# A change to a kernel

A Trainium2 kernel in Tile. Each change is traced through the code before it is run; then its result is given, and at the end why.

## The inputs

From the reference program:

~~~python
D_MODEL = 1024
BATCH = 1
SEQ = 1024
DEPTH = 1
MEM_LEN = 256
POOL_WIDTH = 512
POOL_GROUPS = 4
POOL_GROUP_DIM = POOL_WIDTH // POOL_GROUPS
POOL_WINDOWS = (2, 4, 8, 16)
MEM_HEADS = 4
MEM_HEAD_DIM = 128
MEM_WIDTH = MEM_HEADS * MEM_HEAD_DIM
RWKV_HEAD_DIM = 64
RWKV_WIDTH = D_MODEL
RWKV_HEADS = RWKV_WIDTH // RWKV_HEAD_DIM
DECAY_LORA = 64
ICLR_LORA = 64
VRES_LORA = 32
GATE_LORA = 128
RWKV_COLS = 3 * RWKV_WIDTH + DECAY_LORA + ICLR_LORA + GATE_LORA
N_BRANCH = 3
OFF_Q = POOL_WIDTH
OFF_RWKV = OFF_Q + MEM_WIDTH
OFF_GATE = OFF_RWKV + RWKV_COLS
IN_COLS = OFF_GATE + N_BRANCH * D_MODEL
D_FF = 2816
CONV_WIDTH = 3
NORM_EPS = 1e-6
LNX_EPS = 64e-5
L2_EPS = 1e-12
kernel_name = "hybrid_pool_rwkv7_memxattn_convffn"
~~~

The reference program's inputs, by name, type and shape:

~~~text
x: float32 [1, 1024, 1024]
mem: float32 [1, 256, 1024]
mem_norm: float32 [1024]
norm_mix_pre: float32 [1, 1024]
norm_mix_post: float32 [1, 1024]
w_in: float32 [1, 1024, 7424]
mu_shift: float32 [1, 3328]
pool_w: float32 [1, 4, 128, 128]
pool_b: float32 [1, 512]
pool_scale: float32 [1, 512]
w_proj_pool: float32 [1, 512, 1024]
w_mem_kv: float32 [1, 1024, 1024]
w_proj_mem: float32 [1, 512, 1024]
w0: float32 [1, 1024]
w_up_decay: float32 [1, 64, 1024]
a0: float32 [1, 1024]
w_up_a: float32 [1, 64, 1024]
w_up_g: float32 [1, 128, 1024]
k_k: float32 [1, 1024]
k_a: float32 [1, 1024]
r_k: float32 [1, 16, 64]
ln_x_w: float32 [1, 1024]
ln_x_b: float32 [1, 1024]
v0: float32 [0, 1024]
w_down_v: float32 [0, 1024, 32]
w_up_v: float32 [0, 32, 1024]
w_proj_rwkv: float32 [1, 1024, 1024]
gate_b: float32 [1, 3, 1024]
w_o: float32 [1, 1024, 1024]
norm_ffn_pre: float32 [1, 1024]
norm_ffn_post: float32 [1, 1024]
w_ffn_up: float32 [1, 1024, 5632]
conv_w: float32 [1, 3, 5632]
conv_b: float32 [1, 5632]
w_ffn_down: float32 [1, 2816, 1024]
~~~

## The kernel

This version passes the check below. Parts that the changes do not touch are left out, as marked.

~~~python
import math
from functools import partial
from contextlib import ExitStack
import concourse.bass as bass
import concourse.tile as tile
from concourse import mybir
from concourse._compat import with_exitstack
F32 = mybir.dt.float32
FR = mybir.dt.float32r
AF = mybir.ActivationFunctionType
ALU = mybir.AluOpType
AX = mybir.AxisListType
PSUM = bass.MemoryType.PSUM
DRAM = bass.MemoryType.DRAM
P = 128
T = 1024
D = 1024
KC = D // P
C = 64
NCH = T // C
# ... lines 21 to 26 left out
HK = NF // 2
# ... lines 28 to 38 left out
def trunk_kernel(ctx: ExitStack, tc: tile.TileContext, xT, memT, pvec, w_in, w_kv, w_upd, w_upg,
                 w_pool, w_ppool, w_pmem, w_prwkv, w_o, w_fup, w_fdn, out):
    nc = tc.nc
    V, A, G, PE, SP = nc.vector, nc.scalar, nc.gpsimd, nc.tensor, nc.sync
    const = ctx.enter_context(tc.tile_pool(name="const", bufs=1))
    wp = ctx.enter_context(tc.tile_pool(name="wp", bufs=1))
    psg = ctx.enter_context(tc.tile_pool(name="psg", bufs=2, space=PSUM))
    psk = ctx.enter_context(tc.tile_pool(name="psk", bufs=1, space=PSUM))
    pss = ctx.enter_context(tc.tile_pool(name="pss", bufs=2, space=PSUM))
    psc = ctx.enter_context(tc.tile_pool(name="psc", bufs=1, space=PSUM))
    dram = ctx.enter_context(tc.tile_pool(name="dram", bufs=1, space=DRAM))
    def dtile(shape, name):
        return dram.tile(shape, F32, name=name, tag=name)
# ... lines 52 to 54 left out
    d_g = dtile([8, P, T], "d_g")
    d_bv = dtile([8, P, T], "d_bv")
# ... lines 57 to 66 left out
    def col(name, i):
        o, w = PV[name]
        return pv[:, o + i:o + i + 1]
# ... lines 70 to 75 left out
    bonesr = const.tile([P, P], FR, name="bonesr")
# ... lines 77 to 81 left out
    bones = bonesr.bitcast(F32)
    cent = const.tile([P, 64], F32, name="cent")
    mstrict = const.tile([P, 64], F32, name="mstrict")
# ... lines 85 to 88 left out
    for lo in (0, 64):
# ... lines 90 to 92 left out
        G.affine_select(mstrict[s], mstrict[s], pattern=[[1, 64]], compare_op=ALU.is_ge, fill=0.0,
                        base=-1, channel_multiplier=-1)
# ... lines 95 to 107 left out
    def split(src, hi, lo, lo_eng=None):
        A.copy(hi, src)
        return (lo_eng or V).tensor_tensor(lo, src, hi.bitcast(F32), op=ALU.subtract)
# ... lines 111 to 121 left out
        (V if lo_on_dve[0] else G).tensor_tensor(lo, src, hi.bitcast(F32), op=ALU.subtract)
# ... lines 123 to 131 left out
        ps = Ws()
        ps.c = c
# ... lines 134 to 136 left out
    def load_more(ps, ap, k0, n, kp):
# ... lines 138 to 142 left out
        lo = wp.tile([P, kp, P], FR, name="wlo", tag=f"wlo{ps.c}", bufs=4)
# ... lines 144 to 154 left out
        PE.matmul(ps, wh, xl, start=False, stop=False)
# ... lines 156 to 159 left out
            ps = psg.tile([P, 512], F32, name="psg", tag=f"g{getattr(ws, 'c', 0)}")[:, :width]
# ... lines 161 to 183 left out
    def rstd(dst, ps, eps_col, scale=1.0):
        act(dst, ps, AF.Ln, bias=eps[:, eps_col:eps_col + 1], scale=scale)
        act(dst, dst, AF.Exp, scale=-0.5)
    def later(i, ins, plain=False):
        tc.add_manual_dep(i if plain else i.ins, ins.name, nosync, reason="order")
    table(LN_EXP)
    rw_ctx = ExitStack()
    rw = rw_ctx.enter_context(tc.tile_pool(name="rw", bufs=1))
# ... lines 192 to 203 left out
    for t0, tn in HALVES:
# ... lines 205 to 211 left out
    def plain(t0, ws, sum_, amid=None):
        ts_ = slice(t0, t0 + 512)
        pj = [psg.tile([P, 512], F32, name="psg", tag=f"g{w.c}") for w in ws]
        for k in range(KC):
            x, hi = xr[k][:, ts_], hh[:, k, ts_]
            pool, tag = ((psc, "c"), (psk, "k"))[k % 2]
            sq = pool.tile([P, 512], F32, name="xsq", tag=tag) if k else sum_
# ... lines 219 to 232 left out
    def x_norm(t0, sum_):
        px = pss.tile([P, 512], F32, name="px", tag="s")
        later(PE.matmul(px, ones, sum_, start=True, stop=True), last_mm[0])
        rstd(xrs_[:, t0:t0 + 512], px, 0)
    late = [None]
    def normed(t0, behind=None, after=None):
        ts_ = slice(t0, t0 + 512)
        for k in range(KC):
            i = V.scalar_tensor_tensor(xr[k][:, ts_], xr[k][:, ts_], col("g_mix_pre", k), xrs_[:, ts_],
                                       op0=ALU.mult, op1=ALU.mult)
            if after is not None:
                later(i, after)
            hi = hh[:, k, ts_]
            i = A.copy(hi, xr[k][:, ts_])
            if behind:
                later(i, behind[2 * k + 1])
            V.tensor_tensor(hl[:, k, ts_], xr[k][:, ts_], hi.bitcast(F32), op=ALU.subtract)
    def scaled(ev, t0, ps):
        V.tensor_tensor(ps, ps, xrs_[:, t0:t0 + 512], op=ALU.mult)
        ev(t0, ps)
    def hrhs(t0):
        return lambda k: (hh[:, k, t0:t0 + 512], hl[:, k, t0:t0 + 512])
    def two_gemms(wss, rhs, late):
        pss_ = [psg.tile([P, 512], F32, name="psg", tag=f"g{ws.c}") for ws in wss]
        for ks in (range(late), range(late, KC)):
            for ws, ps in zip(wss, pss_):
# ... lines 259 to 261 left out
    def in_block(j, evac, c=0, log=None, behind=None):
        ws = load_w(w_in[j], KC, c=c)
        for t0, _ in HALVES:
            evac(t0, gemm(ws, hrhs(t0), log=log, behind=behind))
    last_shift = [None]
    def shifted(m, dst):
        zc = wp.tile([P, 1], F32, name="zc", tag="zc", bufs=8)
        def evac(t0, ps):
            d = dst[:, t0:t0 + 512]
            A.activation(d, ps, AF.Identity, scale=omu[:, m:m + 1])
            if t0 == 0:
                V.tensor_copy(zc, ps[:, 511:512])
            else:
                V.scalar_tensor_tensor(d[:, 0:1], zc, col("mu", m), d[:, 0:1], op0=ALU.mult,
                                       op1=ALU.add)
# ... lines 277 to 283 stand in the diff
            if bias is None:
# ... lines 285 to 291 stand in the diff
    ld = lr.tile([P, T], FR, name="ld", tag="ld")
    spare[0] = lr
    la = lr.tile([P, T], FR, name="la", tag="la")
    def up_tiles():
        return (wp.tile([P, 2, P], F32, name="uraw", tag="wraw0", bufs=3),
                wp.tile([P, 2, P], FR, name="uhi", tag="uhi", bufs=2),
                wp.tile([P, P], FR, name="ulo", tag="ulo", bufs=1))
    def load_up(ap):
        raw, hi, lo = up_tiles()
        raw, hi = raw[:, 0], hi[:, 0]
        SP.dma_start(raw, ap)
        split_w(raw, hi, lo)
        return hi, lo
    ulo2 = lr.tile([P, 2, P], FR, name="ulo2")
    G.memset(ulo2.bitcast(F32), 0.0)
    def load_up2(ap):
        raw, hi, _ = up_tiles()
        lo = ulo2
        SP.dma_start(raw, ap)
        G.tensor_scalar(hi, raw, 1.0, 0.0, op0=ALU.mult, op1=ALU.add)
        for e, q in enumerate((slice(0, 64), slice(64, 128))):
            G.tensor_tensor(lo[q, e], raw[q, e], hi[q, e].bitcast(F32), op=ALU.subtract)
        return hi, lo
    def start():
        u = rw.tile([P, T], F32, name="lu", tag="X02")
        gl = rw.tile([P, 4, T], FR, name="gl", tag="AR")
        gr = rw.tile([P, 2, T], F32, name="gr", tag="NT")
# ... lines 319 to 322 left out
        def kv_done(n, t0):
            x_norm(t0, sums[:, n])
            for ev, ps in zip(evs, made[n]):
                scaled(ev, t0, ps)
# ... lines 327 to 332 left out
        SP.dma_start(gr[:, 1], w_upg)
# ... lines 334 to 340 left out
        for t0, _ in HALVES:
            for n, (ev, ws) in enumerate(lo_):
                asked = partial(kv_done, 1, 512) if n == 0 and t0 == 0 else None
                scaled(ev, t0, gemm(ws, hrhs(t0), amid=asked))
# ... lines 345 to 348 left out
        for t0, _ in HALVES:
            for p in range(8):
                ps_ = slice(p * P, (p + 1) * P)
                ws = Ws([(gl[:, 2, ps_], gl[:, 3, ps_])])
                ws.c = 1
                spilled(d_g[p])(t0, gemm(ws, lambda k: (gl[:, 0, t0:t0 + 512], gl[:, 1, t0:t0 + 512])))
        normed(0, after=kv_first[0])
        normed(512, spills, gated[1])
        late[0] = spills[-1]
        act(u[0:64], u[0:64], AF.Tanh)
        later(phase[1][-1], spills[11], True)
        for q, o, l in ((slice(0, 64), slice(64, 128), ld), (slice(64, 128), slice(0, 64), la)):
            A.copy(l[q], u[q])
            V.tensor_tensor(l[o], u[q], l[q].bitcast(F32), op=ALU.subtract)
# ... lines 363 to 372 left out
    def square_sums(src, scale, sq, sp):
        for n, (t0, _) in enumerate(HALVES):
            s = slice(t0, t0 + 512)
            for d in (sp[:, 0, s], sq[:, s]):
                later(A.activation(d, src[:, s], AF.Square, scale=scale), late[0])
            V.tensor_tensor(sp[:, 1, s], sq[:, s], sp[:, 0, s].bitcast(F32), op=ALU.subtract)
        for n, (t0, _) in enumerate(HALVES):
            ps = pss.tile([P, 512], F32, name="phd", tag="s")
            PE.matmul(ps, bonesr, sp[:, 0, t0:t0 + 512], start=True, stop=False)
            PE.matmul(ps, bonesr, sp[:, 1, t0:t0 + 512], start=False, stop=True)
            yield slice(t0, t0 + 512), ps
    def rwkv_group(g, kv):
        tagA, tagB, tagC = ([f"X{i}{(2 * g + n) % 3}" for i in range(2)] for n in range(3))
        sp = rw.tile([P, 2, 2, T], FR, name="sp", tag="AR")
        tBN = [rw.tile([P, 2, T], F32, name=f"tBN{i}", tag=tagC[i]) for i in range(2)]
        tHV = rw.tile([P, 2, 2, T], F32, name="tHV", tag="HV")
        def c3(ap):
            return ap.rearrange("p (c s) -> p c s", s=C)
        BKs = [rw.tile([P, NCH, P], F32, name=f"BK{i}", tag=tagB[i]) for i in range(2)]
        def lengths():
            for i in range(2):
                for s, ps in square_sums(kv[i][:, 0], col("k_k", 2 * g + i), tHV[:, i, 1], sp[:, i]):
                    rstd(tHV[:, i, 1, s], ps, 1)
        if g:
            lengths()
            table(SIGMOID)
        for i in range(2):
            p = 2 * g + i
            uh, ul = load_up2(w_upd[p])
            for t0, _ in HALVES:
                s = slice(t0, t0 + 512)
                for e, l, dst, b in ((0, ld, tBN[i][:, 0, s], "w0"), (1, la, tHV[:, i, 0, s], "a0")):
                    ps = psg.tile([P, 512], F32, name="psu", tag="g0")
                    PE.matmul(ps, uh[:, e], l[:, s], start=True, stop=False)
                    PE.matmul(ps, ul[:, e], l[:, s], start=False, stop=True)
                    act(dst, ps, AF.Sigmoid, bias=col(b, p))
        table(LN_EXP)
        if g == 0:
            lengths()
        AR = rw.tile([P, 2, 3, T], F32, name="AR", tag="AR")
# ... lines 413 to 422 stand in the diff
            t2_, t3_ = tBN[i][:, 0], tBN[i][:, 1]
            t4_, t5_ = tHV[:, i, 0], tHV[:, i, 1]
            r_ = AR[:, i, 1]
            BK = BKs[i]
            V.scalar_tensor_tensor(t5_, t0_, col("k_k", p), t5_, op0=ALU.mult, op1=ALU.mult)
            for t0, _ in HALVES:
                s = slice(t0, t0 + 512)
# ... lines 430 to 432 left out
            V.tensor_copy(Dc[:, p], c3(t3_)[:, :, C - 1])
            in_block(8 + p, shifted(p, r_))
            dst = c3(AR[:, i, 0])
            V.scalar_tensor_tensor(dst[:, :, 1:], c3(t5_)[:, :, 1:], -1.0, c3(t3_)[:, :, :C - 1],
                                   op0=ALU.mult, op1=ALU.mult)
            V.tensor_scalar(dst[:, :, 0], c3(t5_)[:, :, 0], -1.0, None, op0=ALU.mult)
            A.copy(AR[64:128, i, 2], AR[64:128, i, 0])
            V.tensor_tensor(t5_, t5_, t4_, op=ALU.mult)
            V.tensor_tensor(BK[:, :, 0:64], c3(t5_), c3(t2_), op=ALU.mult)
            A.copy(BK[64:128, :, 64:128], BK[64:128, :, 0:64])
            A.activation(t4_, t4_, AF.Identity, scale=col("k_a", p), bias=oka[:, p:p + 1])
            V.tensor_tensor(t4_, t4_, t0_, op=ALU.mult)
            V.tensor_tensor(t2_, t4_, t2_, op=ALU.mult)
            A.copy(BK[0:64, :, 64:128], c3(t2_)[0:64])
            A.copy(BK[64:128, :, 0:64], c3(t2_)[64:128])
            V.scalar_tensor_tensor(t0_, r_, col("r_k", p), t4_, op0=ALU.mult, op1=ALU.mult)
            V.tensor_tensor(r_, r_, t3_, op=ALU.mult)
            vs.append(t1_)
        def bonus(i):
            t0_ = kv[i][:, 0]
            for t0, _ in HALVES:
                s = slice(t0, t0 + 512)
                ps = pss.tile([P, 512], F32, name="pbo", tag="s")
                PE.matmul(ps, bones, t0_[:, s], start=True, stop=True)
                V.tensor_tensor(t0_[:, s], vs[i][:, s], ps, op=ALU.mult)
            A.activation(t0_, t0_, AF.Identity, bias=col("ln_b", 2 * g + i))
            SP.dma_start(d_bv[2 * g + i], t0_)
        BK = BKs
        NT = rw.tile([P, 2, NCH, C], F32, name="NT", tag="NT")
        HV = rw.tile([P, 2, NCH, C], F32, name="HV", tag="HV")
        for i in range(2):
            for c0 in (0, 8):
                ps = pss.tile([P, 8, C], F32, name="pv", tag="s")
                for c in range(8):
                    tsl = slice((c0 + c) * C, (c0 + c + 1) * C)
                    PE.matmul(ps[64:128, c], vs[i][0:64, tsl], cent[0:64], start=True, stop=True)
                    PE.matmul(ps[0:64, c], vs[i][64:128, tsl], cent[64:128], start=True, stop=True)
                A.copy(HV[64:128, i, c0:c0 + 8], ps[64:128])
                A.copy(HV[0:64, i, c0:c0 + 8], ps[0:64])
            spill(d_hv, (g, i), HV[:, i])
        RB = [rw.tile([P, 2, NCH, C], F32, name=f"RB{i}", tag=tagC[i]) for i in range(2)]
        BKN = [rw.tile([P, NCH, P], F32, name=f"BKN{i}", tag=tagA[i]) for i in range(2)]
        NTu = NT.rearrange("p i c t -> p (i c) t")
        quads = [(slice(32 * q, 32 * q + 32), slice(32 * (q % 2), 32 * (q % 2) + 32)) for q in range(4)]
        tb0 = None
        for i in range(2):
            us = slice(NCH * i, NCH * i + NCH)
            for c0 in range(0, NCH, 4):
                def bc(m, q):
# ... lines 482 to 501 stand in the diff
                spill(d_rb, (g, i, e), RB[i][:, e])
            for e in range(3):
                SP.dma_start(d_ar[:, :, g, i, e].rearrange("c p t -> p c t"),
                             AR[:, i, e].rearrange("p (c t) -> p c t", t=2 * C))
            for b in range(2 if i == 0 else 0):
                bonus(b)
            n = NCH if i == 0 else 8
            for c in range(n):
                A.activation(BK[i][:, c], BK[i][:, c], AF.Identity, scale=Dc[:, 2 * g + i, c:c + 1])
            if n < NCH:
                V.tensor_tensor(BK[i][:, n:], BK[i][:, n:],
                                Dc[:, 2 * g + i, n:].unsqueeze(2).broadcast_to([P, NCH - n, P]), op=ALU.mult)
            for c0 in range(0, NCH, 4):
                ps = pss.tile([P, 4, P], F32, name="pt", tag="s")
                for c in range(4):
                    PE.transpose(ps[:, c], BK[i][:, c0 + c], ident)
                A.copy(BKN[i][:, c0:c0 + 4], ps)
            SP.dma_start(d_bk[:, :, g, i].rearrange("c p u s -> p c (u s)"),
# ... lines 520 to 522 left out
            for q, (qs, bs) in enumerate(quads):
                if i == 0 or q < 2:
                    A.copy(tb0[qs, 1, us], NTu[qs, us, bs])
# ... lines 526 to 530 left out
        solve = V.transpose(X, S.rearrange("p u t -> p t u")).ins
# ... lines 532 to 541 left out
        fill_to(48 * (g + 1))
        if g == 3:
            w_queue[0] = A
            fill_to(256, solve)
        for us in (slice(0, NCH), slice(NCH, 2 * NCH)):
            for q, (qs, bs) in enumerate(quads):
                place = V.tensor_copy(NTu[qs, us, bs], X[qs, us]).ins
        Z = tmp
        ends = [(slice(e, e + 32), slice(e + 32, e + 64)) for e in (0, 64)]
        for u0 in (0, 16):
            us = slice(u0, u0 + 16)
            ps = pss.tile([P, 16, 32], F32, name="pz", tag="s")
            for u in range(16):
                for q0, q1 in ends:
                    m = PE.matmul(ps[q1, u], NTu[q0, u0 + u, 32:64], S11[q0, u0 + u], start=True, stop=True)
                    if u0 == u == 0:
                        later(m, place)
            A.copy(Z[32:64, us], ps[32:64])
            V.tensor_copy(Z[96:128, us], ps[96:128])
            ps = pss.tile([P, 16, 32], F32, name="pw", tag="s")
            for u in range(16):
                for q0, q1 in ends:
                    PE.matmul(ps[q0, u], Z[q1, u0 + u], NTu[q1, u0 + u, 32:64], start=True, stop=True)
            for q0, q1 in ends:
                A.copy(NTu[q0, us, 32:64], ps[q0])
        for i in range(2):
            spill(d_nt, (g, i), NT[:, i])
        return nxt
    def spill(dst, at_, src):
# ... lines 571 to 594 stand in the diff
        V.tensor_tensor(y_, y_, gt[0][:, ns], op=ALU.add)
        V.tensor_tensor(y_, y_, gt[1][:, ns], op=ALU.mult)
    def chain(fills):
        lo, up = slice(0, 64), slice(64, 128)
# ... lines 599 to 606 stand in the diff
            ar, nt = ring[:, b % 2], pair[:, b % 2, 0]
            hv = rw.tile([P, 2, 8, 2, C], F32, name="hv", tag=f"X{b % 2}2")
            rb = rw.tile([P, 8, 2, 2 * C], F32, name="rb", tag=f"X{b % 2}1")
            bk = rw.tile([P, 8, 2, P], F32, name="bk", tag=f"X{b % 2}0")
            due.extend([(ar, d_ar[b].rearrange("p g i e t -> p (g i) e t")),
                        (hv[up, 0], d_hv[b, up].rearrange("p g i (u s) -> p (g i) u s", u=2)),
                        (hv[lo, 1], d_hv[b, lo].rearrange("p g i (u s) -> p (g i) u s", u=2)),
                        (nt, d_nt[b].rearrange("p g i t -> p (g i) t")),
                        (bk, d_bk[b].rearrange("p g i u s -> p (g i) u s")),
                        (rb, d_rb[b].rearrange("p g i e t -> p (g i) e t"))])
            held[b] = ar, nt, hv, rb, bk, pair[:, b % 2, 1]
        def send(n, after=None):
            while due and n:
                i = SP.dma_start(*due.pop(0))
                if after is not None:
                    later(i, after)
                n -= 1
        turn = [0]
        def bank(name):
            turn[0] ^= 1
            return (psc if turn[0] else psk).tile([P, 8, C], F32, name=name, tag="c" if turn[0] else "k")
        visits = [0]
        def visit(products, after):
            wide = fill_to(fills(visits[0]))
            visits[0] += 1
            for n, ((out_, l, r), kw) in enumerate(products):
                m = PE.matmul(out_, l, r, **kw)
                if n == 0:
                    later(m, wide)
                if after is not None:
                    later(m, after)
                after = m.ins
            send(1, after)
            return after
        ready = None
        for b in range(2):
            load(b)
            send(6)
        for c in range(NCH):
            b, u = divmod(c, 2)
            if u == 0 and 0 < b < NCH // 2 - 1:
                load(b + 1)
# ... lines 649 to 654 stand in the diff
            row = []
            for i in range(8):
                row.append(((pr[up, i], ar[ko, i, 2, t], hv[ko, 1, i, u]), once))
# ... lines 658 to 673 stand in the diff
                for i in range(8):
                    row.append(((ph[up, i], bk[:, i, u, 64:128], hv[:, 1, i, u]), once))
                    row.append(((ph[lo, i], bk[:, i, u, 0:64], hv[:, 0, i, u]), once))
            for i in range(8):
                kw = dict(start=c == 0 and i == 0, stop=i == 7)
                row.append(((py[lo, i], hv[:, 0, i, u], rb[:, i, 0, t]), kw))
                row.append(((py[up, i], hv[:, 1, i, u], rb[:, i, 1, t]), kw))
            visit(row, ready)
            if c + 1 < NCH:
                hx = held[(c + 1) // 2][2]
                for q, e in ((lo, 0), (up, 1)):
                    if c == 0:
                        ready = V.tensor_copy(hx[q, e, :, 1 - u], ph[q]).ins
# ... lines 687 to 692 stand in the diff
                        V.tensor_tensor(Hn, ph, Hd, op=ALU.add)
                    for i in range(8):
# ... lines 695 to 708 stand in the diff
    filled = []
    def fill_steps(j, evac, behind):
        ws = load_w(w_in[j], KC, c=1)
        for t0, _ in HALVES:
            ps = psg.tile([P, 512], F32, name="psg", tag="g1")
            rhs = hrhs(t0)
            for k in range(KC):
                m = mm3(ps, ws[k], rhs(k), k == 0, k == KC - 1)
                if k == 0 and behind is not None:
                    later(m, behind)
# ... lines 719 to 723 left out
    def fill_to(n, behind=None):
        while len(filled) < n:
            if next(current[0], 0) == 0:
                current[0] = fill_steps(*fill.pop(0), behind)
        return filled[n - 1]
    first_kv = start()
    for lo in (0, 64):
        s = slice(lo, lo + 64)
        V.tensor_scalar(cent[s], ident[s, lo:lo + 64], 1.0, -1.0 / 64, op0=ALU.mult, op1=ALU.add)
    kv = group_kv(0, [first_kv])
# ... lines 734 to 740 stand in the diff
    rw_ctx.close()
    lr_ctx.close()
    at = ctx.enter_context(tc.tile_pool(name="at", bufs=1))
    oh = [at.tile([P, T], FR, name=f"oh{k}", tag=f"m{k}") for k in range(4)]
    ol = [at.tile([P, T], FR, name=f"ol{k}", tag=f"m{k + 4}") for k in range(4)]
    pb_ctx = ExitStack()
    pb = pb_ctx.enter_context(tc.tile_pool(name="pb", bufs=1))
    kv_ctx = ExitStack()
    kvp = kv_ctx.enter_context(tc.tile_pool(name="kvp", bufs=1))
    kh = kvp.tile([P, 4, 256], FR, name="kh")
    kl = kvp.tile([P, 4, 256], FR, name="kl")
    vh = kvp.tile([P, 4, 2, P], FR, name="vh")
    vl = kvp.tile([P, 4, 2, P], FR, name="vl")
    with tc.tile_pool(name="km", bufs=1) as km:
# ... lines 755 to 761 stand in the diff
            pool, tag = ((psc, "c"), (psk, "k"))[k % 2]
            sq = pool.tile([P, 256], F32, name="msqp", tag=tag) if k else total
            A.activation(sq, mraw[k], AF.Square)
            if k:
                V.tensor_tensor(total, total, sq, op=ALU.add)
        m = PE.matmul(pmm[:, :256], ones, total, start=True, stop=True)
        later(m, covered)
        last_mm[0] = mem_read = m.ins
# ... lines 770 to 773 left out
        for k in range(KC):
            V.scalar_tensor_tensor(mraw[k], mraw[k], col("mem_norm", k), mrs, op0=ALU.mult,
                                   op1=ALU.mult)
            split(mraw[k], mh[:, k], ml[:, k], V)
        lo_on_dve[0] = True
        def kv_weights(j):
            raw = km.tile([P, KC, P], F32, name="kvr", tag="mraw", bufs=2)
            SP.dma_start(raw, w_kv[j])
            ws = Ws()
            ws.c = 0
            for k in range(0, KC, 2):
                hi, lo = (wp.tile([P, 2, P], FR, name=nm, tag=nm + "0", bufs=4) for nm in ("whi", "wlo"))
                split_w(raw[:, k:k + 2], hi, lo)
                ws.extend((hi[:, e], lo[:, e]) for e in range(2))
            return ws
        def turned(j, vt):
            pvt = psk.tile([P, 2, P], F32, name="pvt", tag="k")
            for m in range(2):
                PE.transpose(pvt[:, m], vt[:, m * P:(m + 1) * P], ident)
            split(pvt, vh[:, j - 4], vl[:, j - 4], V)
        waiting = []
        for j in range(8):
# ... lines 796 to 801 left out
            else:
                vt = km.tile([P, 256], F32, name="vt", tag="msq", bufs=2)
                A.copy(vt, ps)
# ... lines 805 to 828 left out
        V.tensor_tensor(z, cur, z, op=ALU.subtract)
# ... lines 830 to 833 left out
        for t0, _ in HALVES:
# ... lines 835 to 843 left out
        ph_.append(pb.tile([P, T], FR, name="ph_", tag=f"l{gi}"))
        pl_.append(pb.tile([P, T], FR, name="pl_", tag=f"p{gi}"))
# ... lines 846 to 851 left out
    for hd in range(4):
        for t0, _ in HALVES:
            s = slice(t0, t0 + 512)
            q = as_.tile([P, 512], F32, name="q", tag="q", bufs=2)
            SP.dma_start(q, d_zq[hd][:, s])
# ... lines 857 to 859 left out
            po = pss.tile([P, 512], F32, name="po", tag="s")
            for u in range(2):
                ps = psg.tile([P, 2, 256], F32, name="psco", tag="g0")
                for tt in range(2):
                    ts_ = slice((2 * u + tt) * P, (2 * u + tt + 1) * P)
                    mm3(ps[:, tt], (qh[:, ts_], ql[:, ts_]), (kh[:, hd], kl[:, hd]), True, True)
# ... lines 866 to 874 left out
                pt = (psc if u else psk).tile([P, 2, 2, P], F32, name="ptr", tag="c" if u else "k")
                for tt in range(2):
                    for m in range(2):
                        PE.transpose(pt[:, m, tt], pr[:, tt, m * P:(m + 1) * P], ident)
                pth = as_.tile([P, 2, 256], FR, name="pth", tag="pth", bufs=2)
                ptl = as_.tile([P, 2, 256], FR, name="ptl", tag="ptl")
                split(pt.rearrange("p m t s -> p m (t s)"), pth, ptl, V)
                for m in range(2):
                    mm3(po[:, u * 256:(u + 1) * 256], (vh[:, hd, m], vl[:, hd, m]), (pth[:, m], ptl[:, m]),
                        m == 0, m == 1)
            split(po, oh[hd][:, s], ol[hd][:, s], V)
# ... lines 886 to 892 stand in the diff
    kv_ctx.close()
    h_ctx.close()
    pmp = ctx.enter_context(tc.tile_pool(name="pmp", bufs=1, side="right"))
    pm = [[pmp.tile([P, 512], F32, name=f"pm{k}{n}", tag=f"n{2 * k + n}") for n in range(2)]
          for k in range(KC)]
    gp_ctx = ExitStack()
    gp = gp_ctx.enter_context(tc.tile_pool(name="gp", bufs=1))
    table(SIGMOID)
    for j in range(8):
        ws = load_w(w_pmem[j], 4)
        for n, (t0, _) in enumerate(HALVES):
            s = slice(t0, t0 + 512)
            SP.dma_start(pm[j][n], d_zg[16 + j][:, s])
# ... lines 906 to 908 left out
    for j in range(8):
        ws = load_w(w_ppool[j], 4)
        gt = gp.tile([P, T], F32, name="g0", tag="g0", bufs=2)
        SP.dma_start(gt, d_zg[j])
        act(gt, gt, AF.Sigmoid)
        for n, (t0, _) in enumerate(HALVES):
            s = slice(t0, t0 + 512)
            ps = gemm(ws, lambda k: (ph_[k][:, s], pl_[k][:, s]))
            V.tensor_tensor(gt[:, s], gt[:, s], ps, op=ALU.mult)
            V.tensor_tensor(pm[j][n], pm[j][n], gt[:, s], op=ALU.add)
# ... lines 919 to 921 left out
    yp = y_ctx.enter_context(tc.tile_pool(name="yp", bufs=1, side="right"))
    yq = y_ctx.enter_context(tc.tile_pool(name="yq", bufs=1, side="right"))
    yh, yl = [], []
    for k in range(KC):
        yr = yp.tile([P, T], F32, name="yr", tag="yr", bufs=2)
        yk = yp if k < 6 else yq
        yh.append(yk.tile([P, T], FR, name=f"yh{k}"))
        yl.append(yk.tile([P, T], FR, name=f"yl{k}"))
        SP.dma_start(yr, d_y[k])
# ... lines 931 to 933 left out
    def merge(n, js):
        s = slice(n * 512, n * 512 + 512)
        rhs = lambda k: (yh[k][:, s], yl[k][:, s])
        two = two_gemms([load_w(w_prwkv[j], KC) for j in js[:2]], rhs, 6) if n == 0 else []
        for j in js:
            ws = None if two else load_w(w_prwkv[j], KC)
            gt = yp.tile([P, 512], F32, name="g1", tag="g1", bufs=4)
# ... lines 941 to 953 left out
        A.activation(d, src, AF.Identity, scale=col("cw2", j), bias=col("cb", j))
# ... lines 955 to 973 left out
        V.tensor_tensor(ug, ug, uv, op=ALU.mult)
# ... lines 975 to 1001 left out
        A.activation(d, z, AF.Identity, scale=col("cw2", j), bias=col("cb", j))
# ... lines 1003 to 1005 left out
    class Pair:
# ... lines 1007 to 1017 left out
        def weights(self, n):
# ... lines 1019 to 1024 left out
            src = (self.a11, self.s1, self.s2, self.a12, self.a21, self.s2, self.a22)[n]
# ... lines 1026 to 1082 left out
    def up_pairs(i0, i1):
# ... lines 1084 to 1086 left out
        ready = []
# ... lines 1088 to 1099 left out
    def sumsq(acc, src, first, eng):
        if first:
            A.activation(acc, src, AF.Square)
        else:
            sq = psk.tile([P, 512], F32, name="sq", tag="k")
            A.activation(sq, src, AF.Square)
            eng.tensor_tensor(acc, acc, sq, op=ALU.add)
    def norm(pool, acc, after=None):
        w = acc.shape[-1]
        ps = pss.tile([P, 512], F32, name="psn", tag="s")[:, :w]
        mm = PE.matmul(ps, ones, acc, start=True, stop=True)
        if after is not None:
            tc.add_manual_dep(mm.ins, after.name, nosync, reason="order")
# ... lines 1113 to 1116 left out
    def wo_gemm(n, js):
        s = slice(n * 512, n * 512 + 512)
        for j in js:
# ... lines 1120 to 1128 left out
            if n == 1 and j > 4:
                sq = wp.tile([P, 512], F32, name="sq", tag="st", bufs=3)
# ... lines 1131 to 1134 left out
    def wo_residual(n, after=None):
# ... lines 1136 to 1157 left out
        h2h.append(hf.tile([P, KC, 512], FR, name=f"h2h{n}", tag=f"h2h{n}"))
        h2l.append(hf.tile([P, KC, 512], FR, name=f"h2l{n}", tag=f"h2l{n}"))
    def wo_norm(n, s2, after=None):
# ... lines 1161 to 1190 left out
    for _ in wo_norm(0, s2, last_mm[0]):
# ... lines 1192 to 1242 left out
        for dst, x, y, to in ((o0[k], o1[k], o0[k], T1), (o1[k], o1[4 + k], o1[k], T3),
                              (o1[4 + k], o1[4 + k], o0[k], T2), (o0[4 + k], o0[4 + k], o1[4 + k], None)):
# ... lines 1245 to 1260 left out
    class Sums:
# ... lines 1262 to 1267 left out
        def load(self, e, h, b, **kw):
            eng = G if kw else SP
            src = w_fdn[4 * e:4 * e + 4, :, HK * h:HK * h + HK]
# ... lines 1271 to 1277 left out
    def f_rows(dst, k, n, behind=None):
# ... lines 1279 to 1301 left out
    def down_loads():
        X = panel_slots("X", "h2h0", 0)
# ... lines 1304 to 1308 left out
    fa = f_ctx.enter_context(tc.tile_pool(name="fa", bufs=1))
# ... lines 1310 to 1324 left out
        for t, src in (*split_u, (f, x)):
# ... lines 1326 to 1352 left out
    def plus(dst, ps, op=ALU.add, src=None):
        return V.tensor_tensor(dst, dst if src is None else src, ps, op=op)
    def less(dst, ps, src=None):
        return plus(dst, ps, ALU.subtract, src)
    def square(src, ss, first, eng):
        sq = ss if first else fa.tile([P, 512], F32, name="sq", tag="sq", bufs=2)
# ... lines 1359 to 1379 left out
        A.activation(c22[a], c22[a], AF.Identity, scale=col("g_ffn_post", 4 + a))
# ... lines 1381 to 1422 left out
        xt0.append(pmp.tile([P, 2, 256], F32, name="xt0", tag=f"n{m}"))
# ... lines 1424 to 1433 left out
    def half_down(h, j):
        qs = slice(256 * h, 256 * h + 256)
        ps = psg.tile([P, 2, 256], F32, name="psg", tag=f"g{j // 2}")
# ... lines 1437 to 1440 left out
        sq = fa.tile([P, 2, 256], F32, name="sq", tag="sq", bufs=2)
# ... lines 1442 to 1451 left out
    def half_norm(parts, after=None):
        ps = pss.tile([P, 512], F32, name="psn", tag="s")[:, :256]
# ... lines 1454 to 1473 left out
    V.tensor_tensor(sq0, sq0, sq1, op=ALU.add)
# ... lines 1475 to 1477 left out
    last = [half_down(1, 0)]
# ... lines 1479 to 1541 left out
~~~

## The check

Each version is built for the chip and then run in the instruction-level simulator with its race detector on. The run must end, and the outputs must be finite and agree with the reference within bounds. A version can fail by a data race, a semaphore race, a deadlock, NaN or inf, wrong values, a read of memory that it has not written, or a refusal by the build. The simulator fills memory that was never written with NaN and refuses most reads of bytes that still belong to an earlier tile. Tile gives a tile its slot at its first write; tiles of one tag take their slots in the order in which the code first writes them, while other ready work may be reordered; a deadlock over slots is found when the kernel is built.

## Change 1, to the kernel above

~~~diff
--- before.py
+++ after.py
@@ -277,7 +277,7 @@
             last_shift[0] = V.scalar_tensor_tensor(d[:, 1:512], ps[:, 0:511], col("mu", m), d[:, 1:512],
                                                    op0=ALU.mult, op1=ALU.add).ins
         return evac
-    spills = []
+    spills, store_behind = [], [None]
     def spilled(dst, bias=None):
         def evac(t0, ps):
             st = wp.tile([P, 512], F32, name="st", tag="st", bufs=3)
@@ -285,7 +285,9 @@
                 spills.append(A.copy(st, ps).ins)
             else:
                 A.activation(st, ps, AF.Identity, bias=bias)
-            SP.dma_start(dst[:, t0:t0 + 512], st)
+            i = SP.dma_start(dst[:, t0:t0 + 512], st)
+            if store_behind[0] is not None:
+                later(i, store_behind[0])
         return evac
     lr_ctx = ExitStack()
     lr = lr_ctx.enter_context(tc.tile_pool(name="lr", bufs=1, side="right"))
@@ -413,10 +415,9 @@
         vs = []
         turn = [0]
         def product_bank(name):
-            turn[0] = (turn[0] + 1) % 3
-            shape = [P, 4, 2, C]
-            return pss.tile(shape, F32, name=name, tag="s") if turn[0] else \
-                psk.tile(shape, F32, name=name, tag="k")
+            turn[0] = (turn[0] + 1) % 4
+            pool, tag = ((pss, "s"), (psk, "k"), (pss, "s"), (psc, "c"))[turn[0]]
+            return pool.tile([P, 4, 2, C], F32, name=name, tag=tag)
         for i in range(2):
             p = 2 * g + i
             t0_, t1_ = kv[i][:, 0], kv[i][:, 1]
@@ -482,20 +483,21 @@
                     return m[q].unsqueeze(1).broadcast_to([64, 4, C])
                 cs = slice(c0, c0 + 4)
                 lo, up = slice(0, 64), slice(64, 128)
-                ps = product_bank("ps1")
+                ps = [product_bank("ps1"), product_bank("ps2")]
+                m = None
                 for c in range(4):
                     t = slice((c0 + c) * C, (c0 + c + 1) * C)
-                    PE.matmul(ps[:, c], BK[i][lo, c0 + c], AR[lo, i, 0:2, t], start=True, stop=True)
-                A.copy(RB[i][:, 0, cs], ps[:, :, 1])
-                V.tensor_tensor(NT[lo, i, cs], ps[lo, :, 0], bc(mstrict, lo), op=ALU.mult)
-                V.tensor_tensor(c3(AR[up, i, 0])[:, cs], ps[up, :, 0], bc(mstrict, up), op=ALU.mult)
-                ps = product_bank("ps2")
-                for c in range(4):
-                    t = slice((c0 + c) * C, (c0 + c + 1) * C)
-                    PE.matmul(ps[:, c], BK[i][up, c0 + c], AR[up, i, 1:3, t], start=True, stop=True)
-                A.copy(RB[i][:, 1, cs], ps[:, :, 0])
-                V.tensor_tensor(NT[up, i, cs], ps[up, :, 1], bc(mstrict, up), op=ALU.mult)
-                V.tensor_tensor(c3(AR[lo, i, 2])[:, cs], ps[lo, :, 1], bc(mstrict, lo), op=ALU.mult)
+                    for e, rows in ((1, up), (0, lo)):
+                        m, was = PE.matmul(ps[e][:, c], BK[i][rows, c0 + c], AR[rows, i, e:e + 2, t],
+                                           start=True, stop=True), m
+                        if was is not None:
+                            later(m, was.ins)
+                A.copy(RB[i][:, 0, cs], ps[0][:, :, 1])
+                V.tensor_tensor(NT[lo, i, cs], ps[0][lo, :, 0], bc(mstrict, lo), op=ALU.mult)
+                V.tensor_tensor(c3(AR[up, i, 0])[:, cs], ps[0][up, :, 0], bc(mstrict, up), op=ALU.mult)
+                A.copy(RB[i][:, 1, cs], ps[1][:, :, 0])
+                V.tensor_tensor(NT[up, i, cs], ps[1][up, :, 1], bc(mstrict, up), op=ALU.mult)
+                V.tensor_tensor(c3(AR[lo, i, 2])[:, cs], ps[1][lo, :, 1], bc(mstrict, lo), op=ALU.mult)
             for e in range(2):
                 V.tensor_tensor(RB[i][:, e], RB[i][:, e], mincl.unsqueeze(1).broadcast_to([P, NCH, C]),
                                 op=ALU.mult)
@@ -571,24 +573,29 @@
         for n in at_:
             dst = dst[:, :, n]
         SP.dma_start(dst.rearrange("c p t -> p c t"), src.rearrange("p (c u) s -> p c (u s)", u=2))
-    gates, ready_y = {}, {}
+    gates, ready_y, slot = {}, {}, [None]
     def gate(b):
-        gates[b] = []
-        for src, e in ((d_bv, "ld"), (d_g, "la")):
-            gates[b].append(lr.tile([P, 8, 2 * C], F32, name="gt", tag=e))
-            SP.dma_start(gates[b][-1], src[:, :, b * 2 * C:(b + 1) * 2 * C].rearrange("n p t -> p n t"))
+        gates[b] = lr.tile([P, 8, 2 * C], F32, name="gt", tag="la"), slot[0]
+        for gt, src in zip(gates[b], (d_bv, d_g)):
+            SP.dma_start(gt, src[:, :, b * 2 * C:(b + 1) * 2 * C].rearrange("n p t -> p n t"))
     def store(b):
         SP.dma_start(d_y[:, :, b * 2 * C:(b + 1) * 2 * C].rearrange("n p t -> p n t"), ready_y[b])
-    def outputs(b, n, q, after):
+    def squared(b, n, sq):
+        q = psg.tile([P, 512], F32, name="ysum", tag="g0")
+        for d in (sq[:, 0], q):
+            A.activation(d.rearrange("p (n t) -> p n t", t=2 * C), ready_y[b][:, n:n + 4], AF.Square)
+        V.tensor_tensor(sq[:, 1], q, sq[:, 0].bitcast(F32), op=ALU.subtract)
+        return q
+    def outputs(b, n, sq, q, after):
         y, gt = ready_y[b], gates[b]
         ln_w = pv[:, PV["ln_w"][0]:PV["ln_w"][0] + 8]
         ns = slice(n, n + 4)
         y_, q_ = y[:, ns], q.rearrange("p (n t) -> p n t", t=2 * C)
-        A.activation(q_, y_, AF.Square)
         ps = pss.tile([P, 512], F32, name="pvar", tag="s")
-        m = PE.matmul(ps, bones, q, start=True, stop=True)
+        m = PE.matmul(ps, bonesr, sq[:, 1], start=True, stop=False)
         if after is not None:
             later(m, after)
+        PE.matmul(ps, bonesr, sq[:, 0], start=False, stop=True)
         rstd(q, ps, 2, 1.0 / 64)
         V.tensor_tensor(y_, y_, q_, op=ALU.mult)
         V.tensor_tensor(y_, y_, ln_w[:, ns].unsqueeze(2).broadcast_to([P, 4, 2 * C]), op=ALU.mult)
@@ -599,8 +606,9 @@
         ring = rw.tile([P, 2, 8, 3, 2 * C], F32, name="ring", tag="AR")
         pair = rw.tile([P, 2, 2, 8, 2 * C], F32, name="pair", tag="HV")
         state = rw.tile([P, 4, 8, C], F32, name="Rs", tag="NT")
-        Rs, Hn, Hd = (state[:, n] for n in range(3))
-        root = state[:, 3].rearrange("p n t -> p (n t)")
+        Rs, Hd = (state[:, n] for n in range(2))
+        slot[0] = state[:, 2:4].rearrange("p a n t -> p (a n t)").rearrange("p (n t) -> p n t", n=8)
+        sq = lr.tile([P, 2, 512], FR, name="ysq", tag="ld")
         held = {}
         due = []
         def load(b):
@@ -649,6 +657,8 @@
             ar, nt, hv, rb, bk, y = held[b]
             t = slice(u * C, (u + 1) * C)
             once = dict(start=True, stop=True)
+            if b:
+                q = squared(b - 1, 4 * u, sq)
             pr = bank("pr")
             py = pss.tile([P, 8, C], F32, name="py", tag="s")
             ke, ko = (up, lo) if c == 0 else (slice(0, P), slice(0, P))
@@ -658,16 +668,21 @@
                 row.append(((pr[lo, i], ar[ke, i, 0, t], hv[ke, 0, i, u]), once))
             visit(row, ready)
             made = V.tensor_copy(Rs, pr).ins
-            pu = bank("pu")
+            pu = [bank("pu") for _ in range(2)]
             row = []
             for i in range(8 if c else 0):
                 kw = dict(start=i == 0, stop=False)
                 row.append(((py[lo, i], hv[lo, 0, i, u], ar[lo, i, 1, t]), kw))
                 row.append(((py[up, i], hv[up, 1, i, u], ar[up, i, 1, t]), kw))
-            row += [((pu[q, i], nt[q, i, t], Rs[q, i]), once) for i in range(8) for q in (lo, up)]
+            row += [((pu[i % 2][o, i // 2], nt[q, i, t], Rs[q, i]), once) for i in range(8)
+                    for q, o in ((lo, up if i % 2 else lo), (up, lo if i % 2 else up))]
             last = visit(row, made)
-            V.tensor_copy(hv[lo, 0, :, u], pu[lo])
-            ready = A.copy(hv[up, 1, :, u], pu[up]).ins
+            V.tensor_copy(hv[lo, 0, 0::2, u], pu[0][lo, :4])
+            V.tensor_copy(hv[up, 1, 0::2, u], pu[0][up, :4])
+            A.copy(hv[lo, 0, 1::2, u], pu[1][up, :4])
+            ready = A.copy(hv[up, 1, 1::2, u], pu[1][lo, :4]).ins
+            if b:
+                outputs(b - 1, 4 * u, sq, q, last)
             row = []
             if c + 1 < NCH:
                 ph = bank("ph")
@@ -687,6 +702,7 @@
                     else:
                         ready = V.tensor_tensor(hx[q, e, :, 1 - u], ph[q], Hd[q], op=ALU.add).ins
                 if c + 2 < NCH:
+                    Hn = psg.tile([P, 8, C], F32, name="Hn", tag="g0")
                     if c == 0:
                         V.tensor_copy(Hn, ph)
                     else:
@@ -695,14 +711,12 @@
                         A.activation(Hd[:, i], Hn[:, i], AF.Identity, scale=Dc[:, i, c + 1:c + 2])
             A.copy(y[:, :, t], py)
             ready_y[b] = y
-            if b:
-                outputs(b - 1, 4 * u, root, last)
             if u:
                 if b:
                     store(b - 1)
                 gate(b)
         for n in (0, 4):
-            outputs(b, n, root, None)
+            outputs(b, n, sq, squared(b, n, sq), None)
         store(b)
     fill = [(j, spilled(d_zp[j])) for j in range(4)] + [(4 + j, spilled(d_zq[j])) for j in range(4)]
     fill += [(34 + j, spilled(d_zg[j], col("gate_b", j))) for j in range(24)]
@@ -734,7 +748,7 @@
     hi_on_act[0] = True
     for g in range(4):
         kv = rwkv_group(g, kv)
-    chain(lambda v: 262 + 138 * v // 47)
+    chain(lambda v: 279 + 121 * (v - 1) // 46 if v else 262)
     covered = fill_to(416)
     w_queue[0] = SP
     spare[0] = None
@@ -755,7 +769,9 @@
         mraw = [km.tile([P, 4, 256], F32, name="mraw", tag="mraw", bufs=2) for _ in range(2)]
         mraw = [mraw[k // 4][:, k % 4] for k in range(KC)]
         for k in range(KC):
-            SP.dma_start(mraw[k], memT[k * P:(k + 1) * P])
+            store_behind[0] = SP.dma_start(mraw[k], memT[k * P:(k + 1) * P]).ins
+        covered = fill_to(424)
+        store_behind[0] = None
         pmm = pss.tile([P, 512], F32, name="pmm", tag="s")
         total = km.tile([P, 256], F32, name="msq", tag="msq", bufs=2)
         for k in range(KC):
@@ -886,7 +902,9 @@
         pool_products(hd)
         if hd < 2:
             pool_sums(hd + 2)
-        for j, ev in fill[hd + min(hd, 2):hd + min(hd, 2) + (2 if hd < 2 else 1)]:
+        if hd == 0:
+            fill_to(432)
+        for j, ev in fill[hd + (hd > 1):hd + 1 + (hd > 0)]:
             in_block(j, ev, 1)
     as_ctx.close()
     pz_ctx.close()
~~~

### Trace

1. The hunks in order.
 - `spilled` may add an order edge from its store to `store_behind[0]`.
 - `product_bank` cycles over k, s, c, s.
 - The ps1/ps2 products are interleaved over two banks.
 - `gate` uses lr tag "la" plus `slot[0]`. `squared` is new, with a g0 bank. `outputs` uses two float32r matmuls.
 - `chain`: `state` is re-cut, `sq` takes lr tag "ld", `pu` becomes two banks, `outputs` moves between the pu and ph visits, and `Hn` becomes a g0 bank.
 - The fill schedule changes. `fill_to(424)` comes after the memT loads, `fill_to(432)` in head 0, and the final slices change.

2. Product banks. `turn` goes 1, 2, 3, 0, giving psk "k", pss "s", psc "c", pss "s". Each pair is (k, s) or (c, s), so its two tiles never want the same single slot. The third pair wants k again, and its readers `A.copy(RB...)` and the two V multiplies are already written. psg has 4 banks, psk 1, pss 2 and psc 1, which is 8 in all. No slot cycle arises here.

3. Interleaved operands. For e=1, rows=up reads `AR[up, i, 1:3, t]` into `ps[1]`. For e=0, rows=lo reads `AR[lo, i, 0:2, t]` into `ps[0]`. These are the old operands. Could delayed evacuation change what a product reads? The V writes go to `AR[up, i, 0]` and `AR[lo, i, 2]`, and neither half is read by the matching product. The two row tiles write separate banks, which meets the Trainium skill's PSUM rule on row tiles. In `m, was = PE.matmul(...), m` the right side is evaluated first, so `was` is the previous matmul and each edge points backwards.

4. `pu` routing. i=0: lo to `pu[0][lo,0]`, up to `pu[0][up,0]`. i=1: lo to `pu[1][up,0]`, up to `pu[1][lo,0]`. i=7: lo to `pu[1][up,3]`, up to `pu[1][lo,3]`. In either bank each half of the partitions is fed by one row tile only. The copies read `pu[0][lo,:4]` into `hv[lo,0,0::2]`, `pu[0][up,:4]` into `hv[up,1,0::2]`, `pu[1][up,:4]` into `hv[lo,0,1::2]` and `pu[1][lo,:4]` into `hv[up,1,1::2]`. Counts are 4 and 4, and the owners match. Every product is a lone `start=True, stop=True`, so clearing bits over the bank loses no partial sum.

5. Bank cycle per trip: pr on c, pu[0] on k, pu[1] on c, ph on k. Can pu[1] get c while pr holds it? pr's only reader is `V.tensor_copy(Rs, pr)`, and the pu products need `Rs` anyway. ph needs k after the pu[0] copies, which also produce its operands. At c=0 the same holds. Four draws keep the parity; at c=15 ph is absent and no draw follows.

6. pss "s" per trip: for c of 1 or more py is first written in the pu visit, then pvar. py(c) holds one slot and pvar(c) the other. py(c+1) and pvar(c+1) need these two slots, in whichever order they come free: py(c)'s is freed by `A.copy(y[:, :, t], py)` and pvar(c)'s by `rstd`'s first read. All these readers are earlier in the code. The open py group is in another bank than pvar, so pvar's start flag leaves its bits alone.

7. g0 banks: at c=2 q then Hn; at c=3 q then Hn; at c=13 likewise; c=14 and 15 only q. q's last read is `V.tensor_tensor(y_, y_, q_)` within the same trip, and Hn's is the eighth activation of its trip. Fills use g1. Operand rules: `V.tensor_tensor(Hn, ph, Hd)` has one PSUM input, as has `V.tensor_tensor(sq[:, 1], q, ...)`, and both PSUM outputs are fp32. No GpSimd instruction touches them.

8. `sq`. It holds 2*512*4 = 4096 bytes, as `ld` does at 1024*4. Its first write at c=2 follows all uses of `ld` in group 3. Both halves are written as FR, then `bonesr @ sq[:,1]` starts and `bonesr @ sq[:,0]` ends the sum; hi plus the remainder is the square. At c=3 `squared` rewrites `sq` after both matmuls, a tracked dependency. The input is y(b-1): for c=2, u=0, rows 0:4; for c=3, rows 4:8. y(0) was completed at c=1. In-place scaling touches only its own four rows, so rows 4:8 are still raw at c=3.

9. Gates. `state[:, 2:4]` is 2*8*64 = 1024 words, viewed as [P, 8, 128]. Rs and Hd occupy indices 0 and 1, so no overlap remains since Hn left. gate(b) writes d_bv to la and d_g to the slot; `gt[0]` is added and `gt[1]` multiplied, the right pairing. gate(1) at c=3 follows outputs(0, 4). At the end gate(7) precedes both final `outputs`. `slot[0]` is set in `chain` before the first gate.

10. Fill counts. v=0 gives 262, v=1 gives 279, v=24 gives 279+60=339, v=47 gives 400. These never decrease and stay under 416. A block takes 16 steps, and 32 blocks make 512. At 416, 26 are popped; 424 pops the 27th and does its first half; 432 finishes it; 5 remain. The slices are 0:1, 1:3, 3:4, 4:5, covering exactly those five. Block 27 writes d_zg[18], read only after the head loop, and `hh` stays until `h_ctx.close()`.

11. Could the half-finished block cause a deadlock? Its c=1 weights stay live between 424 and 432. The printed code in between uses whi0/wlo0 and g0, c, k, s. The body of `pool_products` is left out, so whether it draws c=1 weights cannot be read. The store edge points to a memT load already emitted, and that load waits only on rw/lr space, which chain and the fill block popped by `fill_to(416)` free. The fill stores are not needed by chain's end, so this closes.

12. Weighing. No fault follows from the printed lines. The riskiest new access is the two-bank `pu` reuse of pr's bank, closed by `V.tensor_copy(Rs, pr)` standing before the products. What remains open is the half block held across left-out pool code. The forecast is a pass.

Verdict before the run: it passes the check (chance of passing: 82 in 100).

### Result

The version passed the check. It also gave the right result on a Trainium2 chip.

## Why change 1 passed

A near version deadlocked:

~~~text
DeadlockException: Deadlock detected!
Tile gt_6840 (needed by I-6841, InstDMACopy from kernel.py::582) is waiting for a slot of tag 'la' of pool 'lr' (bufs=1); all of that tag's slots are held by la_220.
Tile pv_1264 (needed by I-1265, InstMatmult from kernel.py::469) is waiting for a slot of tag 's' of pool 'pss' (bufs=2); all of that tag's slots are held by pv_1225, pv_1244.
Tile HV_1224 (needed by I-1242, InstTensorCopy from kernel.py::471) is waiting for a slot of tag 'HV' (without tag= or offset=, a tile's tag is its name) of pool 'rw' (bufs=1); all of that tag's slots are held by tHV_940.
[cut]
~~~

From that version to this one (the hunks that bear on the fault; 13 others are left out):

~~~diff
--- before.py
+++ after.py
@@ -389,5 +391,4 @@
         def c3(ap):
             return ap.rearrange("p (c s) -> p c s", s=C)
-        late_v = []
         BKs = [rw.tile([P, NCH, P], F32, name=f"BK{i}", tag=tagB[i]) for i in range(2)]
         def lengths():
@@ -415,8 +416,7 @@
         turn = [0]
         def product_bank(name):
-            turn[0] = (turn[0] + 1) % 3
-            shape = [P, 4, 2, C]
-            return pss.tile(shape, F32, name=name, tag="s") if turn[0] else \
-                psk.tile(shape, F32, name=name, tag="k")
+            turn[0] = (turn[0] + 1) % 4
+            pool, tag = ((pss, "s"), (psk, "k"), (pss, "s"), (psc, "c"))[turn[0]]
+            return pool.tile([P, 4, 2, C], F32, name=name, tag=tag)
         for i in range(2):
             p = 2 * g + i
@@ -447,5 +447,5 @@
             A.copy(BK[0:64, :, 64:128], c3(t2_)[0:64])
             A.copy(BK[64:128, :, 0:64], c3(t2_)[64:128])
-            late_v.append(V.scalar_tensor_tensor(t0_, r_, col("r_k", p), t4_, op0=ALU.mult, op1=ALU.mult))
+            V.scalar_tensor_tensor(t0_, r_, col("r_k", p), t4_, op0=ALU.mult, op1=ALU.mult)
             V.tensor_tensor(r_, r_, t3_, op=ALU.mult)
             vs.append(t1_)
@@ -484,20 +484,19 @@
                 cs = slice(c0, c0 + 4)
                 lo, up = slice(0, 64), slice(64, 128)
-                ps = product_bank("ps1")
+                ps = [product_bank("ps1"), product_bank("ps2")]
+                m = None
                 for c in range(4):
                     t = slice((c0 + c) * C, (c0 + c + 1) * C)
-                    PE.matmul(ps[:, c], BK[i][lo, c0 + c], AR[lo, i, 0:2, t], start=True, stop=True)
-                A.copy(RB[i][:, 0, cs], ps[:, :, 1])
-                V.tensor_tensor(NT[lo, i, cs], ps[lo, :, 0], bc(mstrict, lo), op=ALU.mult)
-                masked = V.tensor_tensor(c3(AR[up, i, 0])[:, cs], ps[up, :, 0], bc(mstrict, up), op=ALU.mult)
-                if i == c0 == 0:
-                    later(late_v[1], masked.ins)
-                ps = product_bank("ps2")
-                for c in range(4):
-                    t = slice((c0 + c) * C, (c0 + c + 1) * C)
-                    PE.matmul(ps[:, c], BK[i][up, c0 + c], AR[up, i, 1:3, t], start=True, stop=True)
-                A.copy(RB[i][:, 1, cs], ps[:, :, 0])
-                V.tensor_tensor(NT[up, i, cs], ps[up, :, 1], bc(mstrict, up), op=ALU.mult)
-                V.tensor_tensor(c3(AR[lo, i, 2])[:, cs], ps[lo, :, 1], bc(mstrict, lo), op=ALU.mult)
+                    for e, rows in ((1, up), (0, lo)):
+                        m, was = PE.matmul(ps[e][:, c], BK[i][rows, c0 + c], AR[rows, i, e:e + 2, t],
+                                           start=True, stop=True), m
+                        if was is not None:
+                            later(m, was.ins)
+                A.copy(RB[i][:, 0, cs], ps[0][:, :, 1])
+                V.tensor_tensor(NT[lo, i, cs], ps[0][lo, :, 0], bc(mstrict, lo), op=ALU.mult)
+                V.tensor_tensor(c3(AR[up, i, 0])[:, cs], ps[0][up, :, 0], bc(mstrict, up), op=ALU.mult)
+                A.copy(RB[i][:, 1, cs], ps[1][:, :, 0])
+                V.tensor_tensor(NT[up, i, cs], ps[1][up, :, 1], bc(mstrict, up), op=ALU.mult)
+                V.tensor_tensor(c3(AR[lo, i, 2])[:, cs], ps[1][lo, :, 1], bc(mstrict, lo), op=ALU.mult)
             for e in range(2):
                 V.tensor_tensor(RB[i][:, e], RB[i][:, e], mincl.unsqueeze(1).broadcast_to([P, NCH, C]),
~~~

The riskiest added lines are the order edges among the PE products, because an edge can close a cycle with a slot. `m, was = PE.matmul(...), m` followed by `later(m, was.ins)` makes each product wait only for the one written just before it. The two banks of a pair come from different tags, k or c and then s, and the `HV` copies that free the pv banks stand earlier and wait for no product.

The near version broke this with `later(late_v[1], masked.ins)`, where `late_v[1]` is written before `masked`. That instruction reads `t4_`, part of `tHV`, so `tHV_940` keeps tag HV. The message shows `HV_1224`, needed by I-1242, waiting for that slot, and `pv_1264` waiting while `pv_1225` and `pv_1244` hold both s banks. Those banks are freed by copies into `HV`. `masked` reads a ps1 bank, which in that version is an s tile written after the pv tiles. The cycle is: HV, `late_v[1]`, `masked`, ps1, the pv copies, HV.

The message prints only the waits for slots, so the link through the edge is read from the code. The `gt_6840` line is likely a consequence. The deciding rule, that slots of a tag go in order of first write, comes from the stated check. The passing version has no edge from `late_v[1]` and issues that multiply unforced.

The trace in hindsight. The forecast was right. Step 3 decided it: the product edges each point "backwards", which the near version's `masked` edge did not. It never followed HV or the pv banks, so that side of the risk stayed untested. Step 6 is loose at c=1, where `if b:` keeps `outputs` from running, so pvar first appears at c=2. Recounted: fill targets 279, 339 and 400, 26 blocks popped at 416, and slices 0:1, 1:3, 3:4, 4:5 over the five left. Step 11 rested on the left-out body of `pool_products`, and step 10's 16 steps per block on left-out lines of `fill_steps`. The build settles the half-block doubt for slots, and the chip result bears out the bank pairing of steps 4 and 5.

To carry over. When a manual order edge is added among Tile instructions, check whether it points to an instruction written later; if so, follow which tile the held-back reader keeps and whether the target's own bank or buffer waits behind that tile's slot.
